# A change to a kernel

A Trainium2 kernel in Tile. Each change is traced through the code before it is run; then its result is given, and at the end why.

## The inputs

From the reference program:

~~~python
D_MODEL = 1024
BATCH = 1
SEQ = 512
DEPTH = 1
HEAD_DIM = 64
POOL_WINDOWS = (2, 4, 8, 16)
POOL_WIDTH = D_MODEL // 4
POOL_GROUP = POOL_WIDTH // len(POOL_WINDOWS)
RWKV_WIDTH = 3 * D_MODEL // 8
RWKV_HEADS = RWKV_WIDTH // HEAD_DIM
DECAY_LORA = 64
ICLR_LORA = 64
GATE_LORA = 128
VRES_LORA = 32
RWKV_GN_EPS = 64e-5
RWKV_COLS = 3 * RWKV_WIDTH + DECAY_LORA + ICLR_LORA + GATE_LORA
MLSTM_WIDTH = D_MODEL - POOL_WIDTH - RWKV_WIDTH
MLSTM_HEADS = MLSTM_WIDTH // HEAD_DIM
MLSTM_CONV = 4
MLSTM_CHUNK = 64
MLSTM_COLS = 4 * MLSTM_WIDTH + 2 * MLSTM_HEADS
D_MIX = POOL_WIDTH + RWKV_WIDTH + MLSTM_WIDTH
D_IN = POOL_WIDTH + RWKV_COLS + MLSTM_COLS
N_EXPERTS = 32
TOP_K = 4
D_FF = D_MODEL
SWIGLU_LIMIT = 7.0
SWIGLU_ALPHA = 1.702
MOE_BLOCK = 256
LN_EPS = 1e-5
DEEPNORM_ALPHA = (2 * DEPTH) ** 0.25
DEEPNORM_BETA = (8 * DEPTH) ** -0.25
kernel_name = 'hybrid_pool_rwkv7_mlstm_moe_deepnorm'
F32 = jnp.float32
~~~

The reference program's inputs, by name, type and shape:

~~~text
x: float32 [1, 512, 1024]
w_in: float32 [1, 1024, 3212]
pool_w: float32 [1, 4, 64, 64]
pool_scale: float32 [1, 256]
rwkv_mu: float32 [1, 1408]
rwkv_w0: float32 [1, 384]
rwkv_w2: float32 [1, 64, 384]
rwkv_a0: float32 [1, 384]
rwkv_a2: float32 [1, 64, 384]
rwkv_g2: float32 [1, 128, 384]
rwkv_kk_scale: float32 [1, 384]
rwkv_ka: float32 [1, 384]
rwkv_rk: float32 [1, 6, 64]
rwkv_lnx_g: float32 [1, 384]
rwkv_lnx_b: float32 [1, 384]
rwkv_v0: float32 [0, 384]
rwkv_v1: float32 [0, 1024, 32]
rwkv_v2: float32 [0, 32, 384]
mlstm_conv_w: float32 [1, 4, 768]
mlstm_conv_b: float32 [1, 768]
mlstm_b_i: float32 [1, 6]
mlstm_b_f: float32 [1, 6]
mlstm_norm_g: float32 [1, 384]
w_out: float32 [1, 1024, 1024]
ln1_g: float32 [1, 1024]
ln1_b: float32 [1, 1024]
router_w: float32 [1, 1024, 32]
router_b: float32 [1, 32]
w_gate_up: float32 [1, 32, 1024, 2048]
b_gate_up: float32 [1, 32, 2048]
w_down: float32 [1, 32, 1024, 1024]
b_down: float32 [1, 32, 1024]
ln2_g: float32 [1, 1024]
ln2_b: float32 [1, 1024]
~~~

## The kernel

This version passes the check below. Parts that the changes do not touch are left out, as marked.

~~~python
import math
from contextlib import ExitStack
import numpy as np
import concourse.bass as bass
import concourse.tile as tile
from concourse import mybir
import concourse._compat as _compat
def _warn_once_fixed(msg, *args, **kwargs):
    kwargs.pop("level", None)
_compat.warn_once_per_call_stack = _warn_once_fixed
_compat.log.warn_once_per_call_stack = _warn_once_fixed
try:
    bass.log.warn_once_per_call_stack = _warn_once_fixed
# ... lines 14 to 17 left out
BF = mybir.dt.bfloat16
# ... lines 19 to 21 left out
OP = mybir.AluOpType
AX = mybir.AxisListType
PSUM = bass.MemoryType.PSUM
DRAM = bass.MemoryType.DRAM
T, D, NT, NK = 512, 1024, 4, 8
NE, FF = 32, 1024
KAPPA = math.exp(-0.5)
ALPHA = 2.0 ** 0.25
CAP = 96
OB = 104
PADROWS = 128
CONST_W = {}
def _consts():
# ... lines 35 to 61 left out
    at, parts = {}, []
    n = 0
    for k, a in cols.items():
        at[k] = (n, a.shape[1])
# ... lines 66 to 72 left out
for _k, _c in PROWS:
# ... lines 74 to 81 stand in the diff
        self.ctx, self.tc, self.nc, self.a = ctx, tc, tc.nc, a
    def setup(self):
        nc, tc, a = self.nc, self.tc, self.a
        self.cp = cp = self.ctx.enter_context(tc.tile_pool(name="const", bufs=1))
        self.dp = self.ctx.enter_context(tc.tile_pool(name="dram", bufs=1, space=DRAM))
# ... lines 87 to 92 left out
        self.tab = self.dp.tile([NE * 512, 2], F32, name="tab")
        self.hd = self.dp.tile([T + PADROWS, D], F32, name="hd")
        self.yd = self.dp.tile([T + PADROWS, D], F32, name="yd")
    def params(self):
        nc, a, cp = self.nc, self.a, self.sp
        prow = cp.tile([NPR, 128], F32, name="prow")
        for key, src in (("mu", a["rwkv_mu"]), ("w0", a["rwkv_w0"]), ("a0", a["rwkv_a0"]),
                         ("kks", a["rwkv_kk_scale"]), ("ka", a["rwkv_ka"]), ("rk", a["rwkv_rk"]),
                         ("cw", a["mlstm_conv_w"]), ("cb", a["mlstm_conv_b"]), ("ps", a["pool_scale"])):
# ... lines 102 to 109 left out
        nc.vector.tensor_scalar(self.omm, self.col("mu", 0, 11), -1.0, 1.0, OP.mult, OP.add)
# ... lines 111 to 120 stand in the diff
        return self.ps.tile([128, 512], F32, name=tag, tag=tag, bufs=4 if tag == "ps" else 2)
    def split(self, src, hi, lo, eng=None):
        nc = self.nc
        nc.scalar.activation(hi, src, AF.Copy)
        return (eng or nc.vector).tensor_tensor(lo, src, hi, OP.subtract)
    def wtiles(self, k, n):
# ... lines 127 to 143 stand in the diff
        for k in range(NK):
# ... lines 145 to 148 left out
    def load_w(self, c0, n, m, eng=None):
        src = self.a["w_in"].rearrange("(k p) c -> p k c", p=128)
        out = []
        for q in range(0, NK, m):
            raw, hi, lo = self.wtiles(m, n)
# ... lines 154 to 157 left out
    def inproj_T(self, c0, eng=None):
# ... lines 159 to 161 left out
        for k in range(NK):
            xh, xl = self.xhi[k // 4][:, k % 4], self.xlo[k // 4][:, k % 4]
            hi, lo = w[k]
            nc.tensor.matmul(p, hi, xh, start=(k == 0), stop=False)
            nc.tensor.matmul(p, hi, xl, start=False, stop=False)
            nc.tensor.matmul(p, lo, xh, start=False, stop=(k == NK - 1))
# ... lines 168 to 187 stand in the diff
                    t = slice(i * 128, i * 128 + 128)
                    xh, xl = self.xhi[k // 4][:, k % 4, t], self.xlo[k // 4][:, k % 4, t]
                    nc.tensor.matmul(ps[i][:, :260], xh, hi, start=(k == 0), stop=False)
                    nc.tensor.matmul(ps[i][:, :260], xh, lo, start=False, stop=False)
                    nc.tensor.matmul(ps[i][:, :260], xl, hi, start=False, stop=(k == NK - 1))
# ... lines 193 to 199 stand in the diff
                    nc.scalar.activation(V[:, 5, 0:64], p[:, 60:124], AF.Copy)
                    nc.scalar.activation(self.so[:, i, 0:136], p[:, 124:260], AF.Tanh, scale=0.5)
                else:
                    nc.scalar.activation(self.so[:, i, 136:384], p[:, 0:248], AF.Tanh, scale=0.5)
                    nc.vector.tensor_tensor(self.gt[:, i], p[:, 248:260], bg, OP.add)
        nc.vector.tensor_scalar(self.so, self.so, 0.5, 0.5, OP.mult, OP.add)
        for i in range(NT):
# ... lines 207 to 218 stand in the diff
            nc.scalar.activation(x, p, AF.Identity, bias=self.col("cb", j), scale=self.col("cw", 18 + j))
            for s in range(1, 4):
                nc.vector.scalar_tensor_tensor(x[:, s:], p[:, :T - s], self.col("cw", 6 * (3 - s) + j), x[:, s:], OP.mult, OP.add)
            nc.scalar.activation(th, x, AF.Tanh, scale=0.5)
            nc.vector.scalar_tensor_tensor((self.q2 if j < 3 else self.k2)[j % 3], th, 1.0, x, OP.add, OP.mult)
    def ml_gates(self):
        nc = self.nc
        pi, pf = self.bank(), self.bank()
# ... lines 227 to 233 stand in the diff
        nc.scalar.activation(ig, pi[0:6], AF.Copy)
        nc.vector.tensor_copy(fg, pf[0:6])
        nc.scalar.activation(ab, fg, AF.Abs)
        nc.scalar.activation(ab, ab, AF.Exp, scale=-1.0)
        nc.scalar.activation(ab, ab, AF.Ln, bias=1.0)
        nc.vector.scalar_tensor_tensor(fg, fg, 0.0, ab, OP.min, OP.subtract)
        v4 = lambda x: x.rearrange("p (i t) -> p i t", i=4)
        nc.gpsimd.memset(one, 1.0)
        nc.gpsimd.memset(v4(one)[:, :, 0:1], 0.0)
        nc.gpsimd.memset(QT, 0.0)
        nc.vector.tensor_tensor_scan(g, one, fg, 0.0, OP.mult, OP.add)
        nc.vector.tensor_tensor_scan(m, fg, ig, 0.0, OP.add, OP.max)
        u = QT[0:6]
        nc.vector.tensor_tensor(u, ig, g, OP.subtract)
        nc.vector.tensor_tensor(w, g, m, OP.subtract)
        nc.sync.dma_start(self.wd, w)
        nc.vector.tensor_tensor(v4(QT[32:38]), v4(u), v4(w)[:, :, 127:128].to_broadcast([6, 4, 128]), OP.add)
        nc.vector.tensor_copy(QT[64:70, 0:128], w[:, 0:128])
        nc.vector.tensor_tensor(v4(QT[64:70])[:, 1:4], v4(w)[:, 1:4], v4(m)[:, 0:3, 127:128].to_broadcast([6, 3, 128]), OP.add)
        nc.vector.tensor_scalar(QT[96:102], m, -1.0, None, OP.mult)
        nc.scalar.activation(QT[32:38], QT[32:38], AF.Exp)
        nc.scalar.activation(QT[64:70], QT[64:70], AF.Exp)
        nc.scalar.activation(QT[96:102], QT[96:102], AF.Exp)
        wl = ab[:, 0:4]
        nc.vector.tensor_copy(wl, v4(QT[64:70])[:, :, 127])
        p = self.bank()
        for j in range(3):
            nc.tensor.matmul(p[:, 4 * j:4 * j + 4], self.c["sel"][0:6, j * 128:j * 128 + 128], wl, start=True, stop=True)
        self.cdec = self.sp.tile([128, 3, 4], F32, name="cdec")
        nc.vector.tensor_copy(self.cdec, p[:, :12].rearrange("p (j i) -> p j i", j=3))
        p = self.bank()
        for i in range(NT):
            nc.tensor.transpose(p[:, i * 128:i * 128 + 128], QT[:, i * 128:i * 128 + 128], self.ident)
        self.Q = self.sp.tile([128, 4, 4, 6], F32, name="Q")
        nc.vector.tensor_copy(self.Q, p.rearrange("p (i q r) -> p i q r", i=4, q=4)[:, :, :, 0:6])
        self.Cb = [z[:, 1536:1926].rearrange("p (j v) -> p j v", j=3) for z in self.sqk]
        self.CF = self.sV1[:, 1560:1950].rearrange("p (j v) -> p j v", j=3)
        for z in self.sqk:
            nc.gpsimd.memset(z[:, 1536:1926], 0.0)
# ... lines 273 to 279 stand in the diff
        y = s[:, 1542:1926].rearrange("p (h v) -> p h v", h=6)
        dn = s[:, 1926:1932]
        nc.sync.dma_start(DW, bass.AP(tensor=self.wd.tensor, offset=self.wd.offset + i * 128, ap=[[0, 128], [T, 6], [1, 128]]))
# ... lines 283 to 332 left out
        nc.gpsimd.tensor_tensor(s[:, 1542:1926], s[:, 1542:1926], self.so[:, i], OP.mult)
# ... lines 334 to 340 stand in the diff
        nc.vector.tensor_scalar(y.bitcast(I32), v.bitcast(I32), 1, None, OP.logical_shift_right)
        nc.vector.tensor_scalar(y.bitcast(I32), y.bitcast(I32), -1, 0x5F3759DF, OP.mult, OP.add)
        for _ in range(3):
# ... lines 344 to 346 left out
    def head_norm(self, src, dst, eps):
        nc, sm = self.nc, self.sp
        st = sm.tile([128, 6, 6], F32, name="bst", bufs=2)
# ... lines 350 to 357 left out
        for h in range(6):
# ... lines 359 to 376 stand in the diff
            for step in range(2 + 2 * j):
                rows = slice(64, 128) if step == 1 + 2 * j else slice(0, 128)
                s = tmp[:, 512 * (1 + step % 3):512 * (2 + step % 3)]
                nc.vector.tensor_copy(s[rows, 0:n], src[rows, 0:n])
                nc.vector.tensor_tensor(s[rows, n:], src[rows, n:], src[rows, :T - n], OP.add)
                if step == 2 * j:
                    low = s
                src = s
                n *= 2
            for rows, x in ((slice(0, 64), low), (slice(64, 128), s)):
                nc.vector.tensor_tensor(d[rows, 0:16], x[rows, 0:16], c["rc"][rows, 16 * j:16 * j + 16], OP.mult)
                nc.vector.tensor_tensor(d[rows, 0:16], d[rows, 0:16], u[rows, 0:16], OP.subtract)
# ... lines 389 to 402 stand in the diff
        nc.scalar.dma_start(self.g2t, self.a["rwkv_g2"])
        self.wdad, self.gd = s[:, 768:1280], s[:, 1280:1792]
        self.one = self.sp.tile([128, 4, 129], BF, name="one")
        nc.gpsimd.memset(self.one, 1.0)
        nc.gpsimd.memset(self.one[:, :, 0:1], 0.0)
        self.shift_mix(self.inproj_T(1408), 9, self.wdad)
        nc.scalar.activation(self.wdad[0:64], self.wdad[0:64], AF.Tanh)
# ... lines 410 to 416 stand in the diff
        self.Sb = [sh[:, 768 + q * 384:1152 + q * 384].rearrange("p (j v) -> p j v", j=3) for q in range(2)]
        nc.gpsimd.memset(sh[:, 768:1536], 0.0)
        self.SF = sh[:, 1536:1728].rearrange("p (j v) -> p j v", j=3)
# ... lines 420 to 426 stand in the diff
                self.lnxg = s[:, 1536:1920]
                self.bcast(self.lnxg, self.a["rwkv_lnx_g"], 384)
            self.R += [s[:, 768 * i:768 * i + 768].rearrange("p (h c) -> p h c", h=6) for i in range(2)]
        self.bon = self.sp.tile([128, NT, 3, 2], F32, name="bon")
        self.bonT = self.sp.tile([128, 512], F32, name="bonT")
        nc.gpsimd.memset(self.bonT, 0.0)
# ... lines 433 to 447 stand in the diff
        v4 = lambda x: x.rearrange("p (i t) -> p i t", i=4)
# ... lines 449 to 458 left out
        nc.scalar.activation(E, cs, AF.Exp, scale=-KAPPA)
        nc.scalar.activation(Ei, cs, AF.Exp, scale=KAPPA)
# ... lines 461 to 465 left out
        self.p_ins = th_ins
        nc.scalar.activation(kk, k, AF.Square, scale=self.col("kks", j))
# ... lines 468 to 481 left out
        rt = self.rt[j]
# ... lines 483 to 489 left out
        cj = slice(j * 128, j * 128 + 128)
# ... lines 491 to 506 left out
        for i in range(NT - 1):
            nc.tensor.matmul(p[:, i * 128:i * 128 + 128], ktt[:, i * 128:i * 128 + 128], self.Vt[:, i, cj], start=True, stop=True)
        for hh in range(2):
            rr = slice(64 * hh, 64 * hh + 64)
            nc.vector.tensor_copy(self.H[rr, j, 0:3], p[rr, :384].rearrange("p (i v) -> p i v", i=3)[:, :, rr])
# ... lines 512 to 518 stand in the diff
                p = self.bank()
# ... lines 520 to 532 left out
            nc.scalar.activation(self.R[i][:, 2 * j:2 * j + 2, 64:128], p[:, 0:128].rearrange("p (h v) -> p h v", h=2), AF.Copy)
# ... lines 534 to 584 stand in the diff
        nc.scalar.activation(self.bon, p.rearrange("p (i j h) -> p i j h", i=NT, j=4)[:, :, 0:3, 0:2], AF.Copy)
# ... lines 586 to 610 stand in the diff
        p = self.bank()
# ... lines 612 to 614 left out
        p = self.bank()
# ... lines 616 to 635 stand in the diff
            p = self.bank()
# ... lines 637 to 640 left out
        if i < NT - 1:
# ... lines 642 to 649 left out
            for hh in range(2):
                r = slice(64 * hh, 64 * hh + 64)
                src = self.SF[r] if i else self.H[r, :, 0]
                nc.vector.tensor_tensor(self.SF[r], p[r, :384].rearrange("p (j v) -> p j v", j=3)[:, :, r], src, OP.add)
                nc.vector.tensor_tensor(sn[r, :, r], self.SF[r], self.Fs[r, :, i].unsqueeze(2).to_broadcast([64, 3, 64]), OP.mult)
        py = self.bank()
        for j in range(3):
            if i:
                nc.tensor.matmul(py[:, j * 128:j * 128 + 128], self.rt[j][:, i * 128:i * 128 + 128], st[:, j], start=True, stop=False)
# ... lines 659 to 670 stand in the diff
        nc.scalar.activation(g, p[:, :384], AF.Copy)
# ... lines 672 to 680 left out
    def prod3(self, o, x, w, first, last):
        nc = self.nc
        nc.tensor.matmul(o, x[0], w[0], start=first, stop=False)
        nc.tensor.matmul(o, x[0], w[1], start=False, stop=False)
# ... lines 685 to 703 stand in the diff
            ps = [self.bank("pi" if i < 2 else "pm") for i in range(NT)]
# ... lines 705 to 711 stand in the diff
            for i in range(NT):
                r = self.res[i][:, c0:c0 + 512]
# ... lines 714 to 720 stand in the diff
                raw = self.wp.tile([128, WC], F32, name="wraw", tag="wraw", bufs=self.wbufs["wraw"])[:, :512]
                nc.sync.dma_start(raw, self.a["w_out"][k * 128:k * 128 + 128, 512 * z:512 * z + 512])
# ... lines 723 to 736 stand in the diff
        self.bcast(self.rb, self.a["router_b"], NE)
    def layer_norm(self, sm, r, g, b):
        nc = self.nc
        st = sm.tile([128, 2, 6], F32, name="lst", bufs=2)
# ... lines 741 to 752 left out
    def out_second(self, i, mixr):
        nc, sp, c = self.nc, self.sp, self.c
        mr = [self.wp.tile([128, WC], F32R, name=nm, tag=nm, bufs=self.wbufs[nm])[:, :384].rearrange("p (k t) -> p k t", k=3) for nm in ("whi", "wlo")]
# ... lines 756 to 761 left out
        for half in range(2):
            cs = slice(512 * half, 512 * half + 512)
            p = self.bank("pi")
            for q in range(3):
                self.prod3(p, [z[:, q] for z in mr], self.wo[q][half], q == 0, q == 2)
# ... lines 767 to 773 stand in the diff
            p = self.bank("pm")
# ... lines 775 to 777 left out
        nc.scalar.activation(ah, r, AF.Copy, scale=ALPHA)
# ... lines 779 to 794 left out
        rt = sp.tile([128, 32], F32, name="rt", bufs=2)
# ... lines 796 to 817 left out
        for k in range(4):
            st = nc.gpsimd.indirect_dma_start(out=self.tab, out_offset=bass.IndirectOffsetOnAxis(ap=di[:, k:k + 1], axis=0),
# ... lines 820 to 823 left out
    def routing_setup(self):
        nc, sp, c = self.nc, self.sp, self.c
# ... lines 826 to 830 left out
        mb = sp.tile([128, NT, NE], BF, name="mkb")
# ... lines 832 to 838 stand in the diff
        nc.gpsimd.dma_start(self.tab.rearrange("(e s) c -> e (s c)", e=NE), s[0:NE, 0:1024])
# ... lines 840 to 842 left out
# ... lines 843 to 852 stand in the diff
# ... lines 853 to 860 left out
        self.gate = cp.tile([128, 3 * NE], F32, name="gate")
# ... lines 862 to 873 left out
    def moe_pools(self, ctx):
        tc = self.tc
        self.nchunk = 0
        self.mw = ctx.enter_context(tc.tile_pool(name="moe", bufs=1, reuse_waits="tile"))
        self.ring = ctx.enter_context(tc.tile_pool(name="ring", bufs=1, reuse_waits="tile"))
        self.mps = ctx.enter_context(tc.tile_pool(name="mps", bufs=1, space=PSUM))
    def moe_biases(self):
        nc, a = self.nc, self.a
        self.bg = [self.mw.tile([128, 512], F32R, name=f"bg{q}") for q in range(2)]
# ... lines 883 to 888 left out
        nc.scalar.dma_start(t[:, 512:768], bass.AP(tensor=b.tensor, offset=b.offset, ap=[[1024, NE], [256, 4], [1, 256]]))
# ... lines 890 to 914 stand in the diff
# ... lines 915 to 918 left out
    def expert_xT(self, e, x):
# ... lines 920 to 928 left out
        bt = self.mw.tile([128, 768], F32, name="bt", bufs=2)
# ... lines 930 to 963 left out
        col = slice(g * NE + e, g * NE + e + 1)
        o = self.mw.tile([128, 256], F32, name="eo", bufs=6)
        nc.vector.tensor_tensor(o, p, bt[:, 512:768], OP.add)
        nc.scalar.activation(o, o, AF.Copy, scale=self.gate[:, col])
# ... lines 968 to 972 left out
        ps = [self.dn_bank() for _ in range(3)]
# ... lines 974 to 1010 left out
    def overflow(self):
        nc, tc = self.nc, self.tc
        most = nc.values_load(self.mxi[0:1, 0:1], min_val=0, max_val=T)
        with tc.If(most > CAP):
            with ExitStack() as ctx:
                pool = ctx.enter_context(tc.tile_pool(name="ov", bufs=1))
                wp = ctx.enter_context(tc.tile_pool(name="ovw", bufs=4))
# ... lines 1018 to 1034 left out
        bb = pool.tile([1, 3 * D], F32, name="obb")
# ... lines 1036 to 1072 left out
    def tail(self, out):
        nc, tc, a = self.nc, self.tc, self.a
        with tc.tile_pool(name="tail", bufs=1, reuse_waits="tile") as tp:
# ... lines 1076 to 1085 left out
def trunk(tc, a, out):
    nc = tc.nc
# ... lines 1088 to 1110 stand in the diff
                t.rwkv_base()
                t.rwkv_base_out()
                w = [t.rwkv_inv(i) for i in range(NT)]
# ... lines 1114 to 1120 stand in the diff
                    t.out_second(i, t.rwkv_post(i, w[i]))
                t.tables()
# ... lines 1123 to 1143 left out
~~~

## The check

Each version is built for the chip and then run in the instruction-level simulator with its race detector on. The run must end, and the outputs must be finite and agree with the reference within bounds. A version can fail by a data race, a semaphore race, a deadlock, NaN or inf, wrong values, a read of memory that it has not written, or a refusal by the build. The simulator fills memory that was never written with NaN and refuses most reads of bytes that still belong to an earlier tile. Tile gives a tile its slot at its first write; tiles of one tag take their slots in the order in which the code first writes them, while other ready work may be reordered; a deadlock over slots is found when the kernel is built.

## Change 1, to the kernel above

~~~diff
--- before.py
+++ after.py
@@ -74,8 +74,7 @@
     PAT[_k] = _n
     _n += _c
 NPR = _n
-SLOT = 2048
-TSLOT = 2064
+SLOTS = {"x": (2048, 4), "r": (2048, 10), "t": (2064, 4), "v": (2048, 3)}
 WC = 520
 class Trunk:
     def __init__(self, ctx, tc, a):
@@ -111,10 +110,9 @@
         self.half = cp.tile([128, 9], F32, name="half")
         for i, key in enumerate(("w0", "a0", "ka")):
             nc.vector.tensor_scalar(self.half[:, 3 * i:3 * i + 3], self.col(key, 0, 3), 0.5, None, OP.mult)
-    def slot(self, name, dt=F32):
-        return self.gp.tile([128, SLOT], dt, name=name, tag="g", bufs=self.nslot)
-    def tslot(self, name, tag="t"):
-        return self.tp.tile([128, TSLOT], F32, name=name, tag=tag, bufs=4 if tag == "t" else 1)
+    def slot(self, tag, name, dt=F32):
+        n, bufs = SLOTS[tag]
+        return (self.vp if tag == "v" else self.gp).tile([128, n], dt, name=name, tag=tag, bufs=bufs)
     def col(self, key, j, n=1):
         return self.pc[:, PAT[key] + j:PAT[key] + j + n]
     def bank(self, tag="ps"):
@@ -127,17 +125,17 @@
         return [self.wp.tile([128, WC], dt, name=nm, tag=nm, bufs=self.wbufs[nm])[:, :k * n].rearrange("p (k c) -> p k c", k=k)
                 for nm, dt in (("wraw", F32), ("whi", F32R), ("wlo", F32R))]
     def bcast(self, t, src, n):
-        self.nc.scalar.dma_start(t, bass.AP(tensor=src.tensor, offset=src.offset, ap=[[0, 128], [1, n]]))
+        return self.nc.scalar.dma_start(t, bass.AP(tensor=src.tensor, offset=src.offset, ap=[[0, 128], [1, n]]))
     def load_x(self):
         nc = self.nc
-        self.xhi = [self.slot(f"xhi{q}", F32R)[:, :2048].rearrange("p (k t) -> p k t", k=4) for q in range(2)]
-        self.xlo = [self.slot(f"xlo{q}", F32R)[:, :2048].rearrange("p (k t) -> p k t", k=4) for q in range(2)]
+        self.xhi = [self.slot("x", f"xhi{q}", F32R)[:, :2048].rearrange("p (k t) -> p k t", k=4) for q in range(2)]
+        self.xlo = [self.slot("x", f"xlo{q}", F32R)[:, :2048].rearrange("p (k t) -> p k t", k=4) for q in range(2)]
         xs = [None] * NT
         for half in range(2):
             c = slice(512 * half, 512 * half + 512)
             for i in range(NT):
                 if half == 0 and i % 2 == 0:
-                    x = self.tslot(f"xraw{i}")
+                    x = self.slot("t", f"xraw{i}")
                 if half == 0:
                     xs[i] = x[:, (i % 2) * 1024:(i % 2) * 1024 + 1024]
                 nc.sync.dma_start(xs[i][:, c], self.a["x"][i * 128:(i + 1) * 128, c])
@@ -168,20 +166,19 @@
         return p
     def ml_vo(self):
         nc = self.nc
-        s = self.sV1 = self.slot("V1")
+        s = self.sV1 = self.slot("t", "V1")
         self.V1 = s[:, :1560].rearrange("p (i h v) -> p i h v", i=NT, h=6)
-        nc.gpsimd.memset(self.V1[:, :, :, 64:65], 1.0)
-        s = self.slot("so")
+        self.after(nc.gpsimd.memset(self.V1[:, :, :, 64:65], 1.0), self.base_ins)
+        s = self.slot("t", "so")
         self.so = s[:, :1536].rearrange("p (i c) -> p i c", i=NT)
         self.gt = s[:, 1536:1584].rearrange("p (i c) -> p i c", i=NT)
         bg = s[:, 1584:1596]
         self.normg = s[:, 1596:1980]
-        self.bcast(self.normg, self.a["mlstm_norm_g"], 384)
-        self.bcast(bg[:, 0:6], self.a["mlstm_b_i"], 6)
-        self.bcast(bg[:, 6:12], self.a["mlstm_b_f"], 6)
+        for t, n, w in ((self.normg, "mlstm_norm_g", 384), (bg[:, 0:6], "mlstm_b_i", 6), (bg[:, 6:12], "mlstm_b_f", 6)):
+            self.after(self.bcast(t, self.a[n], w), self.base_ins)
         for q in range(3):
             w = self.load_w(2432 + 260 * q, 260, 2)
-            ps = [self.bank(("pi" if i < 2 else "pm") if q == 1 else "ps") for i in range(NT)]
+            ps = [self.bank("pi" if i < 2 else "pm") for i in range(NT)]
             for k in range(NK):
                 hi, lo = w[k]
                 for i in range(NT):
@@ -193,7 +190,7 @@
             for i in range(NT):
                 p, V = ps[i], self.V1[:, i]
                 if q == 0:
-                    nc.scalar.activation(V[:, 0:4, 0:64], p[:, :256].rearrange("p (h v) -> p h v", h=4), AF.Copy)
+                    self.after(nc.scalar.activation(V[:, 0:4, 0:64], p[:, :256].rearrange("p (h v) -> p h v", h=4), AF.Copy), self.base_ins)
                     nc.vector.tensor_copy(V[:, 4, 0:4], p[:, 256:260])
                 elif q == 1:
                     nc.scalar.activation(V[:, 4, 4:64], p[:, 0:60], AF.Copy)
@@ -207,12 +204,11 @@
             nc.gpsimd.tensor_tensor(self.so[:, i], self.so[:, i], self.normg, OP.mult)
     def ml_qk(self):
         nc = self.nc
-        qs, ks = self.sqk = self.slot("qs"), self.slot("ks")
+        qs, ks = self.sqk = self.slot("v", "qs"), self.slot("v", "ks")
         self.q2 = [qs[:, j * 512:j * 512 + 512] for j in range(3)]
         self.k2 = [ks[:, j * 512:j * 512 + 512] for j in range(3)]
+        tmp = self.slot("v", "cv")
         for j in range(6):
-            if j % 2 == 0:
-                tmp = self.tslot("cv")
             p = self.inproj_T(1664 + 128 * j)
             x = tmp[:, (j % 2) * 1024:(j % 2) * 1024 + 512]
             th = tmp[:, (j % 2) * 1024 + 512:(j % 2) * 1024 + 1024]
@@ -227,7 +223,7 @@
         for i in range(NT):
             nc.tensor.transpose(pi[0:6, i * 128:i * 128 + 128], self.gt[:, i, 0:6], self.ident)
             nc.tensor.transpose(pf[0:6, i * 128:i * 128 + 128], self.gt[:, i, 6:12], self.ident)
-        s1, s2 = self.tslot("ga"), self.tslot("gb")
+        s1, s2 = self.slot("x", "ga"), self.slot("x", "gb")
         ig, fg, ab, g = (s1[0:6, q * 512:q * 512 + 512] for q in range(4))
         m, w, one = (s2[0:6, q * 512:q * 512 + 512] for q in range(3))
         QT = s2[:, 1536:2048]
@@ -273,7 +269,7 @@
     def ml_chunk(self, i, st):
         nc, c = self.nc, self.c
         t = slice(i * 128, i * 128 + 128)
-        s = self.tslot("mlc", "m")
+        s = self.slot("v", "mlc")
         DW = s[:, 0:768].rearrange("p (h t) -> p h t", h=6)
         hn = s[:, 768:1158].rearrange("p (h v) -> p h v", h=6)
         ke = s[:, 1158:1542].rearrange("p (h v) -> p h v", h=6)
@@ -334,7 +330,10 @@
         p = self.bank("pm")
         for k in range(3):
             nc.tensor.transpose(p[:, k * 128:k * 128 + 128], s[:, 1542 + k * 128:1670 + k * 128], self.ident)
+        if i == 0:
+            self.mm = self.slot("t", "mm")[:, :1536].rearrange("p (k t) -> p k t", k=3)
         self.ml_ins = nc.scalar.activation(self.mm[:, :, t], p[:, :384].rearrange("p (k t) -> p k t", k=3), AF.Copy)
+        self.after(self.ml_ins, self.base_ins)
         return sn
     def rsqrt(self, y, v, t):
         nc = self.nc
@@ -359,18 +358,16 @@
             nc.scalar.activation(dst[:, h], src[:, h], AF.Identity, bias=rs[:, 3, h:h + 1], scale=rs[:, 1, h:h + 1])
     def pool(self):
         nc, c = self.nc, self.c
-        s0 = self.tslot("pbd")
+        s0 = self.slot("v", "pbd")
         bd = s0[:, 0:256].rearrange("p (j c) -> p j c", j=2)
         nc.gpsimd.memset(bd, 0.0)
         for g in range(4):
             r = slice(64 * (g % 2), 64 * (g % 2) + 64)
             nc.scalar.dma_start(bd[r, g // 2, r], self.a["pool_w"][g])
-        s = self.slot("mmT")
-        self.mm = s[:, :1536].rearrange("p (k t) -> p k t", k=3)
-        self.yp = [s[:, 1536:2048], self.sp.tile([128, 512], F32, name="yp")]
+        self.yp = self.sp.tile([128, 512], F32, name="yp")
         for j in range(2):
             p = self.inproj_T(128 * j)
-            tmp = self.tslot("ptmp")
+            tmp = self.slot("v", "ptmp")
             u, d = tmp[:, 0:512], s0[:, 512 + 512 * j:1024 + 512 * j]
             nc.scalar.activation(u, p, AF.Copy)
             src, s, n = u, None, 1
@@ -389,14 +386,16 @@
                 nc.vector.scalar_tensor_tensor(d[rows, 16:], x[rows, 16:], c["rp"][rows, j:j + 1], u[rows, 16:], OP.mult, OP.subtract)
             p = self.bank()
             nc.tensor.matmul(p, bd[:, j], d, start=True, stop=True)
-            nc.scalar.activation(self.yp[j], p, AF.Copy, scale=self.col("ps", j))
+            for i in range(NT):
+                t = slice(i * 128, i * 128 + 128)
+                nc.scalar.activation(self.yp[:, t] if j else self.M[i][3], p[:, t], AF.Copy, scale=self.col("ps", j))
     def shift_mix(self, p, j, dst):
         nc = self.nc
         nc.scalar.activation(dst, p, AF.Copy, scale=self.omm[:, j:j + 1])
         nc.vector.scalar_tensor_tensor(dst[:, 1:], p[:, :T - 1], self.col("mu", j), dst[:, 1:], OP.mult, OP.add)
     def rwkv_lora(self):
         nc = self.nc
-        s = self.slot("lora")
+        s = self.slot("r", "lora")
         self.w2t, self.g2t = s[:, 0:384], s[:, 384:768]
         nc.scalar.dma_start(self.w2t[0:64], self.a["rwkv_w2"])
         nc.scalar.dma_start(self.w2t[64:128], self.a["rwkv_a2"])
@@ -410,7 +409,7 @@
         self.shift_mix(self.inproj_T(1536), 10, self.gd)
         nc.scalar.activation(self.gd, self.gd, AF.Tanh, scale=0.5)
         nc.vector.tensor_scalar(self.gd, self.gd, 0.5, 0.5, OP.mult, OP.add)
-        sv, sb, sh = self.slot("Vt"), self.slot("Bt"), self.slot("H")
+        sv, sb, sh = self.slot("r", "Vt"), self.slot("r", "Bt"), self.slot("r", "H")
         self.Vt = sv[:, :1536].rearrange("p (i c) -> p i c", i=NT)
         self.Bt = sb[:, :1536].rearrange("p (i c) -> p i c", i=NT)
         self.H = sh[:, 0:768].rearrange("p (j i v) -> p j i v", j=3, i=NT)
@@ -420,7 +419,7 @@
         self.rt = [sv[:, 1536:2048], sb[:, 1536:2048]]
         self.R = []
         for q in range(2):
-            s = self.slot(f"R{q}")
+            s = self.slot("r", f"R{q}")
             if q == 0:
                 self.rt.append(s[:, 1536:2048])
             else:
@@ -433,15 +432,15 @@
         self.Fs = self.sp.tile([128, 3, NT], F32, name="Fs")
         self.M = []
         for i in range(NT):
-            s = self.slot(f"M{i}")
+            s = self.slot("r", f"M{i}")
             self.M.append((s[:, 0:768].rearrange("p (h t) -> p h t", h=6), s[:, 768:1536].rearrange("p (h t) -> p h t", h=6),
-                           s[:, 1536:1920]))
+                           s[:, 1536:1920], s[:, 1920:2048]))
     def rwkv_prep(self, j):
         nc, c = self.nc, self.c
         h = self.half
         def proj(n):
             return self.inproj_T(256 + {"r": 0, "k": 384, "v": 768}[n] + 128 * j, nc.gpsimd if j else None)
-        s1, s2 = self.tslot("t1"), self.tslot("t2")
+        s1, s2 = self.slot("t", "t1"), self.slot("t", "t2")
         cs, E, Ei, sg = (s1[:, q * 516:q * 516 + 516].rearrange("p (i t) -> p i t", i=4) for q in range(4))
         th, k, kk, nr = (s2[:, q * 512:q * 512 + 512] for q in range(4))
         kt, at, bt, u = s1[:, 0:512], s1[:, 1548:2060], nr, kk
@@ -512,7 +511,7 @@
         for i in range(NT):
             ti = slice(i * 128, i * 128 + 128)
             tm = self.sp.tile([128, 2, 2, 128], F32, name="mkv", bufs=2)
-            mab, mrb, yrk = self.M[i]
+            mab, mrb, yrk, _ = self.M[i]
             for hh in range(2):
                 hd = 2 * j + hh
                 rows = slice(64 * hh, 64 * hh + 64)
@@ -534,51 +533,59 @@
             nc.scalar.activation(yrk[:, cj], p[:, 128:256], AF.Copy)
     def rwkv_base(self):
         nc = self.nc
-        sa, sb = self.tslot("ba"), self.tslot("bb")
-        f = lambda s, q: s[0:96, q * 1024:q * 1024 + 1024].rearrange("p (a b) -> p a b", a=32)
-        mb, xb, pr, xt = f(sa, 0), f(sa, 1), sb[0:96, 0:1024], f(sb, 1)
-        md, xd, xtd = (self.dp.tile([96, 32, 32], F32, name=n) for n in ("md", "xd", "xtd"))
+        sa, sb = self.slot("t", "ba"), self.slot("t", "bb")
+        mb, xb = (sa[0:96, q * 1024:q * 1024 + 1024].rearrange("p (a b) -> p a b", a=32) for q in range(2))
+        pr = sb[0:96, 0:256]
+        v24 = lambda x: x.rearrange("p (n t) -> p n t", n=24)
+        dc, xtc, xc = sb[:, 1280:2048], v24(sb[:, 512:1280]), v24(sb[:, 1280:2048])
+        md, xd = (self.dp.tile([128, 24, 32], F32, name=n) for n in ("md", "xd"))
+        quad = lambda z: z.rearrange("(q s) n t -> q n s t", q=4)
         for i in range(NT):
             for q in range(4):
-                b, o = 32 * q, i * 24 + q * 6
-                nc.sync.dma_start(md[o:o + 6].rearrange("h s t -> s h t"), self.M[i][0][b:b + 32, :, b:b + 32])
-        nc.sync.dma_start(mb, md)
-        self.after(nc.gpsimd.memset(xb, 0.0), self.p_ins)
+                b = slice(32 * q, 32 * q + 32)
+                src, dst = self.M[i][0][b, :, b], v24(dc)[b, 6 * i:6 * i + 6]
+                d = nc.gpsimd.tensor_copy(dst, src) if q % 2 else nc.scalar.activation(dst, src, AF.Copy)
+                self.after(d, self.p_ins)
+        nc.sync.dma_start(md, v24(dc))
+        nc.sync.dma_start(mb, quad(md))
+        self.base_ins = nc.gpsimd.memset(xb, 0.0)
+        self.after(self.base_ins, self.p_ins)
         nc.gpsimd.memset(sa[0:96, 1024:2048:33], 1.0)
         for t in range(31):
             v = pr[:, :(t + 1) * (31 - t)].rearrange("p (j s) -> p j s", j=t + 1)
             nc.vector.tensor_tensor(v, xb[:, 0:t + 1, t].unsqueeze(2).to_broadcast([96, t + 1, 31 - t]),
                                     mb[:, t, t + 1:].unsqueeze(1).to_broadcast([96, t + 1, 31 - t]), OP.mult)
             nc.vector.tensor_tensor(xb[:, 0:t + 1, t + 1:], xb[:, 0:t + 1, t + 1:], v, OP.add)
-        nc.scalar.activation(xt, xb.rearrange("p s t -> p t s"), AF.Copy)
-        self.base_out = (xb, xt, xd, xtd)
+        nc.sync.dma_start(quad(xd), xb)
+        nc.sync.dma_start(xtc, xd)
+        nc.vector.transpose(sb[:, 1280:2048], sb[:, 512:1280])
+        self.base_out = (xtc, xc)
     def after(self, ins, what):
         self.tc.add_manual_dep(ins.ins, what.ins.name, mybir.DependencyInfo(mybir.DependencyClass.NoSync, mybir.DependencyReason.DATA),
                                reason="storage")
     def rwkv_base_out(self):
         nc = self.nc
-        xb, xt, xd, xtd = self.base_out
-        nc.sync.dma_start(xd, xb)
-        nc.scalar.dma_start(xtd, xt)
+        xtc, xc = self.base_out
         self.XT, self.X = [], []
-        sx = self.slot("X")
-        self.after(nc.gpsimd.memset(sx[:, :1536], 0.0), self.m_ins)
-        self.lnxb = sx[:, 1536:1920]
+        sx = self.slot("x", "X")
+        self.after(nc.gpsimd.memset(sx[0:64, :1536], 0.0), self.m_ins)
+        self.lnxb = self.w2t
         self.bcast(self.lnxb, self.a["rwkv_lnx_b"], 384)
         for q2 in range(2):
-            s1 = self.tslot("XT")
+            s1 = self.slot("x", "XT")
             self.after(nc.gpsimd.memset(s1[:, :1536], 0.0), self.m_ins)
             for ii in range(2):
                 i = 2 * q2 + ii
                 XT = s1[:, ii * 768:ii * 768 + 768].rearrange("p (h t) -> p h t", h=6)
                 X = sx[:, i * 384:i * 384 + 384].rearrange("p (h t) -> p h t", h=6)
                 for q in range(4):
-                    b, o = 32 * q, i * 24 + q * 6
-                    bx = b % 64
-                    nc.sync.dma_start(XT[b:b + 32, :, b:b + 32], xd[o:o + 6].rearrange("h s t -> s h t"))
-                    nc.scalar.dma_start(X[b:b + 32, :, bx:bx + 32], xtd[o:o + 6].rearrange("h s t -> s h t"))
+                    b = slice(32 * q, 32 * q + 32)
+                    nc.scalar.activation(XT[b, :, b], xtc[b, 6 * i:6 * i + 6], AF.Copy)
+                    if q < 2:
+                        nc.gpsimd.tensor_copy(X[b, :, b], xc[b, 6 * i:6 * i + 6])
                 self.XT.append(XT)
                 self.X.append(X)
+        self.yb = self.slot("x", "YB")
         p = self.bank()
         for i in range(NT):
             nc.tensor.transpose(p[:, i * 128:i * 128 + 128], self.bonT[:, i * 128:i * 128 + 128], self.ident)
@@ -586,25 +593,26 @@
     def rwkv_inv(self, i):
         nc = self.nc
         X, XT, M, R = self.X[i], self.XT[i], self.M[i][0], self.R[i]
-        s = self.tslot(f"W{i}", "m" if i == 2 else "t")
-        W = s[:, 0:768].rearrange("p (k h c) -> p k h c", k=2, h=6)
-        AT = s[:, 768:1152].rearrange("p (j t) -> p j t", j=3)
-        U = s[:, 1152:1536].rearrange("p (h v) -> p h v", h=6)
-        YB = s[:, 1536:1920].rearrange("p (h v) -> p h v", h=6)
+        xtc, xc = (z[:, 6 * i:6 * i + 6] for z in self.base_out)
+        W = R.rearrange("p h c -> p (h c)").rearrange("p (k h c) -> p k h c", k=2, h=6)
+        m = M.rearrange("p h t -> p (h t)")
+        AT = m[:, 0:384].rearrange("p (j t) -> p j t", j=3)
+        U = m[:, 384:768].rearrange("p (h v) -> p h v", h=6)
+        YB = self.yb[:, 384 * i:384 * i + 384].rearrange("p (h v) -> p h v", h=6)
         YA = YB[:, :, 0:32]
         for b in (0, 64):
             lo, hi = slice(b, b + 32), slice(b + 32, b + 64)
             p = self.bank()
             for h in range(6):
-                nc.tensor.matmul(p[hi, h * 32:h * 32 + 32], M[lo, h, hi], X[lo, h, 0:32], start=True, stop=True)
+                nc.tensor.matmul(p[hi, h * 32:h * 32 + 32], M[lo, h, hi], xc[lo, h], start=True, stop=True)
             nc.vector.tensor_copy(YA[hi], p[hi, :192].rearrange("p (h s) -> p h s", h=6))
             p = self.bank()
-            p2 = self.bank()
             for h in range(6):
-                nc.tensor.matmul(p[lo, h * 32:h * 32 + 32], YA[hi, h], XT[hi, h, hi], start=True, stop=True)
+                nc.tensor.matmul(p[lo, h * 32:h * 32 + 32], YA[hi, h], xtc[hi, h], start=True, stop=True)
             if b == 0:
+                p2 = self.bank()
                 for h in range(6):
-                    nc.tensor.matmul(p2[hi, h * 32:h * 32 + 32], XT[hi, h, hi], YA[hi, h], start=True, stop=True)
+                    nc.tensor.matmul(p2[hi, h * 32:h * 32 + 32], xtc[hi, h], YA[hi, h], start=True, stop=True)
                 nc.scalar.activation(X[hi, :, 0:32], p2[hi, :192].rearrange("p (h s) -> p h s", h=6), AF.Copy)
             nc.vector.tensor_copy(XT[lo, :, hi], p[lo, :192].rearrange("p (h s) -> p h s", h=6))
         lo, hi = slice(0, 64), slice(64, 128)
@@ -616,20 +624,24 @@
         for h in range(6):
             nc.tensor.matmul(p[lo, h * 64:h * 64 + 64], YB[hi, h], XT[hi, h, hi], start=True, stop=True)
         nc.vector.tensor_copy(XT[lo, :, hi], p[lo, :384].rearrange("p (h s) -> p h s", h=6))
+        ps = [self.bank() for _ in range(2)]
+        for h in range(6):
+            nc.tensor.matmul(ps[h // 3][:, h % 3 * 128:h % 3 * 128 + 128], XT[:, h], R[:, h], start=True, stop=True)
         for g in range(2):
-            p = self.bank()
-            for h in range(3):
-                nc.tensor.matmul(p[:, h * 128:h * 128 + 128], XT[:, 3 * g + h], R[:, 3 * g + h], start=True, stop=True)
-            nc.scalar.activation(W[:, :, 3 * g:3 * g + 3], p[:, :384].rearrange("p (h k s) -> p k h s", h=3, k=2), AF.Copy)
+            src = ps[g][:, :384].rearrange("p (h k s) -> p k h s", h=3, k=2)
+            if g:
+                nc.vector.tensor_copy(W[:, :, 3 * g:3 * g + 3], src)
+            else:
+                nc.scalar.activation(W[:, :, 3 * g:3 * g + 3], src, AF.Copy)
         p = self.bank()
         for j in range(3):
             nc.tensor.transpose(p[:, j * 128:j * 128 + 128], W[:, 0, 2 * j:2 * j + 2], self.ident)
-        nc.vector.tensor_copy(AT, p[:, :384].rearrange("p (j t) -> p j t", j=3))
-        return W, AT, U, s
+        self.inv_ins = nc.vector.tensor_copy(AT, p[:, :384].rearrange("p (j t) -> p j t", j=3))
+        return W, AT, U, R.rearrange("p h c -> p (h c)")
     def rwkv_chain(self, i, st, w):
         nc = self.nc
-        W, AT, U, s = w
-        yf = s[:, 1536:1920]
+        W, AT, U, _ = w
+        yrk = self.M[i][2]
         if i == 0:
             U = W[:, 1]
         else:
@@ -659,12 +671,12 @@
             for hh in range(2):
                 h = 2 * j + hh
                 nc.tensor.matmul(py[:, h * 64:h * 64 + 64], self.M[i][1][:, h], U[:, h], start=(i == 0), stop=(i == 0 or hh == 1))
-        nc.vector.tensor_tensor(yf, py[:, :384], self.M[i][2], OP.add)
+        nc.vector.tensor_tensor(yrk, py[:, :384], yrk, OP.add)
         return sn
     def rwkv_post(self, i, w):
         nc = self.nc
         s = w[3]
-        g, b, yf = s[:, 0:384], s[:, 384:768], s[:, 1536:1920]
+        g, b, yf = s[:, 0:384], s[:, 384:768], self.M[i][2]
         v6 = lambda x: x.rearrange("p (h v) -> p h v", h=6)
         p = self.bank()
         nc.tensor.matmul(p[:, :384], self.gd[:, i * 128:(i + 1) * 128], self.g2t, start=True, stop=True)
@@ -685,19 +697,23 @@
         nc.tensor.matmul(o, x[1], w[0], start=False, stop=last)
     def out_first(self):
         nc = self.nc
-        sl = [self.slot(f"mix{q}", F32R) for q in range(3)]
+        sl = [self.slot("v", f"mix{q}", F32R) for q in range(3)]
         mix = {}
-        for n, (k, src) in enumerate([(0, self.yp[0]), (1, self.yp[1])] + [(5 + q, self.mm[:, q]) for q in range(3)]):
-            hi, lo = ([sl[z // 4][:, z % 4 * 512:z % 4 * 512 + 512] for z in (2 * n, 2 * n + 1)])
-            self.after(nc.scalar.activation(hi, src, AF.Copy), self.m_ins)
-            nc.gpsimd.tensor_tensor(lo, src, hi, OP.subtract)
+        for n, k in enumerate((0, 1, 5, 6, 7)):
+            hi, lo = (sl[z // 4][:, z % 4 * 512:z % 4 * 512 + 512] for z in (2 * n, 2 * n + 1))
+            for t in ([slice(i * 128, i * 128 + 128) for i in range(NT)] if k == 0 else [slice(0, 512)]):
+                src = self.M[t.start // 128][3] if k == 0 else self.yp if k == 1 else self.mm[:, k - 5]
+                self.after(nc.scalar.activation(hi[:, t], src, AF.Copy), self.ml_ins)
+                nc.gpsimd.tensor_tensor(lo[:, t], src, hi[:, t], OP.subtract)
             mix[k] = (hi, lo)
         self.res = []
         for q in range(2):
-            s = self.slot(f"res{q}")
+            s = self.slot("x", f"res{q}")
             for j in range(2):
                 r = s[:, j * 1024:j * 1024 + 1024]
-                self.after(nc.scalar.dma_start(r, self.a["x"][(2 * q + j) * 128:(2 * q + j + 1) * 128]), self.m_ins)
+                d = nc.scalar.dma_start(r, self.a["x"][(2 * q + j) * 128:(2 * q + j + 1) * 128])
+                self.after(d, self.inv_ins)
+                self.after(d, self.ml_ins)
                 self.res.append(r)
         for half in range(2):
             c0 = 512 * half
@@ -705,7 +721,7 @@
             for k in (0, 1, 5, 6, 7):
                 raw, hi, lo = self.wtiles(1, 512)
                 nc.sync.dma_start(raw[:, 0], self.a["w_out"][k * 128:k * 128 + 128, c0:c0 + 512])
-                self.split(raw, hi, lo)
+                self.split(raw, hi, lo, nc.gpsimd)
                 for i in range(NT):
                     t = slice(i * 128, i * 128 + 128)
                     self.prod3(ps[i], [z[:, t] for z in mix[k]], [hi[:, 0], lo[:, 0]], k == 0, k == 7)
@@ -714,7 +730,7 @@
                 self.gate_ins = nc.vector.scalar_tensor_tensor(r, r, ALPHA, ps[i], OP.mult, OP.add)
     def out_second_weights(self):
         nc = self.nc
-        s = [self.slot(f"wo{q}", F32R) for q in range(3)]
+        s = [self.slot("x" if q < 2 else "t", f"wo{q}", F32R) for q in range(3)]
         self.wo = [[(s[q][:, 512 * z:512 * z + 512], s[q][:, 1024 + 512 * z:1536 + 512 * z]) for z in range(2)] for q in range(3)]
         for z in range(2):
             for q, k in enumerate((2, 3, 4)):
@@ -723,14 +739,12 @@
                 hi, lo = self.wo[q][z]
                 self.after(nc.scalar.activation(hi, raw, AF.Copy), self.gate_ins)
                 nc.gpsimd.tensor_tensor(lo, raw, hi, OP.subtract)
-        s = self.slot("ln1")
+        s = self.slot("t", "ln1")
         self.lng, self.lnb = s[:, 0:1024], s[:, 1024:2048]
-        self.ring_ins = []
         for t, n in ((self.lng, "ln1_g"), (self.lnb, "ln1_b")):
             src = self.a[n]
             d = nc.scalar.dma_start(t, bass.AP(tensor=src.tensor, offset=src.offset, ap=[[0, 128], [1, D]]))
             self.after(d, self.gate_ins)
-            self.ring_ins.append(d)
         self.rw = self.sp.tile([128, NK, NE], F32, name="rw")
         nc.scalar.dma_start(self.rw, self.a["router_w"].rearrange("(k p) e -> p k e", p=128))
         self.rb = self.sp.tile([128, NE], F32, name="rb")
@@ -767,7 +781,7 @@
             nc.vector.tensor_tensor(r[:, cs], p, r[:, cs], OP.add)
         self.layer_norm(sp, r, self.lng, self.lnb)
         nc.scalar.dma_start(self.hd[t], r)
-        s = self.tslot("hT")
+        s = self.slot("t", "hT")
         hT = s[:, 0:1024].rearrange("p (k t) -> p k t", k=NK)
         ah = s[:, 1024:2048]
         for q in range(2):
@@ -832,7 +846,7 @@
         self.mk = [m[:, i] for i in range(NT)]
         self.mkb = [mb[:, i] for i in range(NT)]
         self.tabw = []
-        s = self.tslot("tabi")
+        s = self.slot("v", "tabi")
         v = s[0:NE, 0:1024].rearrange("p (s c) -> p s c", c=2)
         nc.gpsimd.iota(v[:, :, 0], pattern=[[0, 4], [1, 128]], base=T, channel_multiplier=0, allow_small_or_imprecise_dtypes=True)
         nc.gpsimd.memset(v[:, :, 1], 0.0)
@@ -843,10 +857,10 @@
     def tables(self):
         nc, sp, cp, c = self.nc, self.sp, self.cp, self.c
         tt = sp.tile([NE, CAP, 2], F32, name="tt")
-        nc.sync.dma_start(tt, self.tab.rearrange("(e s) c -> e s c", e=NE)[:, 0:CAP])
-        rep = self.tslot("rep")[0:NE, :2 * 512].rearrange("p (z g q t) -> p z g q t", z=2, g=4, q=4)
+        nc.scalar.dma_start(tt, self.tab.rearrange("(e s) c -> e s c", e=NE)[:, 0:CAP])
+        rep = self.slot("t", "rep")[0:NE, :2 * 512].rearrange("p (z g q t) -> p z g q t", z=2, g=4, q=4)
         for q in range(4):
-            nc.vector.tensor_copy(rep[:, :, 0:3, q], tt.rearrange("p (g t) c -> p c g t", g=3))
+            self.ring_ins = nc.vector.tensor_copy(rep[:, :, 0:3, q], tt.rearrange("p (g t) c -> p c g t", g=3))
         tk = sp.tile([NE, CAP], F32, name="tk")
         nc.vector.tensor_copy(tk, tt[:, :, 0])
         p = self.bank()
@@ -890,25 +904,28 @@
         self.split(t[:, 0:512], *self.bg)
         self.split(t[:, 512:768], *self.bd)
     def chunk(self):
-        n = self.nchunk % (self.nslot + self.nring)
+        n = self.nchunk % (18 + self.nring)
+        tag = "r" if n < 10 else "t" if n < 14 else "x" if n < 18 else "e"
         self.nchunk += 1
-        if n < self.nslot:
-            return self.slot("wc")
-        return self.ring.tile([128, 2048], F32, name="wc", tag="wc", bufs=self.nring)
+        if tag == "e":
+            w = self.ring.tile([128, 2048], F32, name="wc", tag="wc", bufs=self.nring)
+        else:
+            w = self.slot(tag, "wc")[:, 0:2048]
+        return w, self.m_ins if tag == "r" else self.ring_ins
     def expert_load(self, e):
         nc, a = self.nc, self.a
         g, d = [], []
         for k in range(NK):
-            w = self.chunk()
+            w, gate = self.chunk()
             i = nc.sync.dma_start(w, a["w_gate_up"][e, k * 128:(k + 1) * 128])
             if e < 2:
-                self.after(i, self.ring_ins[-1])
+                self.after(i, gate)
             g.append(w.rearrange("p (s c f) -> p c s f", s=2, c=4))
         for k in range(0, NK, 2):
-            w = self.chunk()
+            w, gate = self.chunk()
             i = nc.sync.dma_start(w.rearrange("p (k c) -> p k c", k=2), a["w_down"][e, k * 128:(k + 2) * 128].rearrange("(k p) c -> p k c", p=128))
             if e < 2:
-                self.after(i, self.ring_ins[-1])
+                self.after(i, gate)
             d += [w[:, 0:1024], w[:, 1024:2048]]
         return g, d
     def expert_gather(self, e):
@@ -1088,23 +1105,16 @@
     with ExitStack() as ctx:
         t = Trunk(ctx, tc, a)
         t.setup()
-        t.nslot, t.nring, t.wbufs = 16, 3, dict(wraw=2, whi=3, wlo=3)
+        t.nring, t.wbufs = 1, dict(wraw=2, whi=3, wlo=3)
         with ExitStack() as c0:
             t.gp = c0.enter_context(tc.tile_pool(name="gp", bufs=1))
             with ExitStack() as c1:
                 t.sp = c1.enter_context(tc.tile_pool(name="small", bufs=1))
                 t.wp = c1.enter_context(tc.tile_pool(name="wp", bufs=1))
-                t.tp = c1.enter_context(tc.tile_pool(name="tp", bufs=1))
+                t.vp = c1.enter_context(tc.tile_pool(name="vp", bufs=1))
                 t.ps = c1.enter_context(tc.tile_pool(name="psum", bufs=1, space=PSUM))
                 t.params()
                 t.load_x()
-                t.pool()
-                t.ml_vo()
-                t.ml_qk()
-                t.ml_gates()
-                st = None
-                for i in range(NT):
-                    st = t.ml_chunk(i, st)
                 t.rwkv_lora()
                 for j in range(3):
                     t.rwkv_prep(j)
@@ -1114,7 +1124,14 @@
                 st = None
                 for i in range(NT):
                     st = t.rwkv_chain(i, st, w[i])
+                t.pool()
                 t.routing_setup()
+                t.ml_qk()
+                t.ml_vo()
+                t.ml_gates()
+                st = None
+                for i in range(NT):
+                    st = t.ml_chunk(i, st)
                 t.out_first()
                 t.out_second_weights()
                 for i in range(NT):
~~~

### Trace

1. The diff, in order:
 - `SLOTS` replaces the single 16-slot tag by x (4 slots), r (10) and t (4) in `gp`, and v (3) in the new pool `vp`.
 - `slot` takes the tag; `bcast` returns its instruction.
 - `load_x`: xhi0, xhi1, xlo0, xlo1 take x; the raw tiles take t.
 - `ml_vo`: V1 and so in t, gated on `base_ins`; all three trips use banks pi, pi, pm, pm.
 - `ml_qk`: qs, ks and one `cv` in v. `ml_gates`: ga, gb in x. `ml_chunk`: mlc in v, mm in t.
 - `pool`: pbd and two ptmp in v; yp half goes to `M[i][3]`.
 - `rwkv_lora` and M: tag r. `rwkv_prep`: t1, t2 in t.
 - `rwkv_base`: ba, bb in t, DRAM layout [128, 24, 32], a DVE transpose.
 - `rwkv_base_out`: X, XT, XT, YB in x. `rwkv_inv`: W over R, AT and U over M.
 - `rwkv_chain` and `rwkv_post` keep yf in `M[i][2]`.
 - `out_first`, `out_second_weights`, `tables`, `chunk`: new tags and gates.
 - `trunk`: `pool`, `ml_qk`, `ml_vo`, `ml_gates` and `ml_chunk` move behind `rwkv_chain`.

2. Space. x 32768 + r 81920 + t 4·8256 = 33024 give 147712 bytes in `gp`, and v adds 24576: 172288 per partition. Before: 16·8192 + 5·8256 = 172352. The trunk shrinks by 64 bytes. In the expert phase `gp` grows by 16640 and the ring shrinks by 16384: 256 bytes more. The left-out tiles make the full sum impossible to form; growth is tiny.

3. Rewritten base. `md` is [128, 24, 32]. `quad` views it as (q n) s t, 96 rows of 32 by 32, which matches `mb` of 96 partitions. Row index 6i+h within each q matches `v24(dc)[b, 6 * i:6 * i + 6]`. All 24 columns are written by NT = 4 trips of 6. `dc` spans 1280:2048 = 768 = 24·32. `xc` is that same range, written later by the transpose after `md` has been read; Tile orders the overlap. The transpose acts on 32×32 blocks, as the Trainium skill states for VectorE, so each [s, t] block flips in place. This closes. `pr` of 256 columns: the maximum of (t+1)(31−t) is 16·16 = 256 at t = 15. Exact fit.

4. W over R: the matmuls into both `ps` banks read all of R before either copy writes W, and the two banks are allocated together. The copies read only PSUM. No stale read there.

5. x tag. Question: when does X get a slot? Tile order in x: xhi0, xlo0, xhi1, xlo1 fill all four. X, XT, XT and YB come next, and each needs one of the four released. A release depends on every accessor. The readers of xhi and xlo after `load_x` are the `inproj_T` calls and the `ml_vo` matmuls `nc.tensor.matmul(ps[i][:, :260], xh, hi, ...)`. After the change these include `pool`, `ml_qk` (six calls) and `ml_vo`, all written after `rwkv_inv` and `rwkv_chain`. So YB, the fourth, can be written only when the last `ml_vo` product has read x. Other ready work may move ahead, so this is possible only if those projections need nothing from the inverse.

6. PSUM tag ps. `rwkv_inv(0)`: the first bank takes `M[lo, h, hi]` times `xc[lo, h]`, needing no X. Then `nc.vector.tensor_copy(YA[hi], ...)` writes `self.yb`, which waits by step 5. The second `p = self.bank()` is first written by a matmul reading `YA[hi, h]`, so it waits too. Tiles of one tag are first written in code order, so every later ps tile waits behind it, whichever slots are free.

7. `pool`, now behind them. Its block product is `p = self.bank()` followed by `nc.tensor.matmul(p, bd[:, j], d, start=True, stop=True)`; the default tag is ps. Hence it waits for all ps tiles of `rwkv_inv` and `rwkv_chain`. Both `bd` and `d` lie in `s0`, the tile pbd, so pbd is not released until then.

8. v tag, three slots. Order: pbd, ptmp, ptmp, tabi (from `routing_setup`), then in `ml_qk` cv (written by the first activation into x), qs (first `q2` write), ks (first `k2` write at j = 3). With pbd held, two slots circulate: both ptmp free up after d, tabi after its DMA, then cv and qs occupy them. Both live on: cv to j = 5, qs into `ml_chunk`. ks can only have pbd's slot. So the write of `k2[0]` at j = 3 waits on pbd.

9. Can the projections still finish without ks? Trip j = 3: x and th go to the second half of cv; the `k2` write that reads them is stuck. Trip j = 4 uses the first half, whose j = 2 readers are done. Trip j = 5 writes x to the second half again and must wait for j = 3's stuck read, so its projection bank is not drained. The tag used in `inproj_T` is on a left-out line. If it is pi (two banks), `ml_vo` q = 0 asks for two pi banks and gets only one. If pm, the same holds for its two pm banks. If ps, `pool`'s own projection already waits by step 6. With 4 + 2 + 2 banks filling all eight, no fourth tag of `bank` fits.

10. Closing the circle: `ml_vo`'s matmuls wait for j = 5's bank, which waits for ks, which waits for pbd, which waits for the ps bank of `pool`, which waits behind `rwkv_inv`'s second bank, which waits for YA in YB, which waits for xlo/xhi to be released by `ml_vo`. Every link is a slot or data dependence or the code order of first writes within a tag; no reordering removes one. In the earlier version `pool` and `ml_qk` stood before the inverse, so no such chain existed.

11. Remaining places, briefly. `out_first` gates on `ml_ins`, `inv_ins`: both are set earlier in code. `chunk` covers 10 + 4 + 4 + 1 tiles. `lnxb = self.w2t` has 384 columns on 128 partitions, after its rwkv readers. Nothing there is met sooner than step 10.

12. Forecast: the slot cycle of step 10 holds on every schedule and is found when the kernel is built, ahead of any value or race. A deadlock is expected.

Verdict before the run: it deadlocks (chance of passing: 10 in 100).

### Result

The version deadlocked.

~~~text
DeadlockException: Deadlock detected!
Tile X_1208 (needed by I-1209, InstMemset from kernel.py::571) is waiting for a slot of tag 'x' of pool 'gp' (bufs=4); all of that tag's slots are held by xhi0_103, xhi1_104, xlo0_105, xlo1_106.
Tile wc_3816 (needed by I-3817, InstDMACopy from kernel.py::920) is waiting for a slot of tag 'r' of pool 'gp' (bufs=10); all of that tag's slots are held by Bt_262, H_263, M0_272, M1_273, M2_274, M3_275, R0_265, R1_266, Vt_261, lora_173.
Tile ks_1749 (needed by I-2468, InstMemset from kernel.py::268) is waiting for a slot of tag 'v' of pool 'vp' (bufs=3); all of that tag's slots are held by cv_1750, pbd_1614, qs_1748.
Tile pi_2040 (needed by I-2046, InstMatmult from kernel.py::187) is waiting for a slot of tag 'pi' (without tag= or offset=, a tile's tag is its name) of pool 'psum' (bufs=2); all of that tag's slots are held by pi_1978, pi_2039.
Tile wraw_2153 (needed by I-2156, InstDMACopy from kernel.py::152) is waiting for a slot of tag 'wraw' (without tag= or offset=, a tile's tag is its name) of pool 'wp' (bufs=2); all of that tag's slots are held by wraw_2033, wraw_2147.
Tile whi_2034 (needed by I-2037, InstActivation from kernel.py::122) is waiting for a slot of tag 'whi' (without tag= or offset=, a tile's tag is its name) of pool 'wp' (bufs=3); all of that tag's slots are held by whi_2016, whi_2022, whi_2028.
If the tiles on a line above must be live at the same time, raise bufs= for their tag or give some of them another tag.
  line 1157, in kernel: with tile.TileContext(nc) as tc:
~~~

## Trying a fix

Steps 5 to 10 found this ring: X_1208 waits for xhi0_103 to xlo1_106, ks_1749 for pbd_1614, pi_2040 behind pi_1978. Only `pool`'s `bank()` still queues behind the inverse in ps; pi, whose later pi_2039 was granted, is demonstrably clear.

~~~diff
--- before.py
+++ after.py
@@ -385,5 +385,5 @@
                 nc.vector.tensor_tensor(d[rows, 0:16], d[rows, 0:16], u[rows, 0:16], OP.subtract)
                 nc.vector.scalar_tensor_tensor(d[rows, 16:], x[rows, 16:], c["rp"][rows, j:j + 1], u[rows, 16:], OP.mult, OP.subtract)
-            p = self.bank()
+            p = self.bank("pi")
             nc.tensor.matmul(p, bd[:, j], d, start=True, stop=True)
             for i in range(NT):
~~~

The block product no longer waits for YB, so pbd frees a v slot for ks, `ml_qk` drains pi_1978, and `ml_vo` can release x for X, both XT and YB. Each projection and product fit the two pi banks, and no byte is added. What remains is risk the deadlock hid: left-out bank tags in `rwkv_chain`, later t and x turnover, and values of the rewritten base. These look sound where printed, so passing is likelier than not. Chance of passing: 72 in 100.

The patched version was refused by the build.

~~~text
ValueError: Unable to balance aps with more than 3 dims for APs ba_1119 and md_1121 with shapes [96, 32, 1, 32] and [4, 24, 32, 32]; aps [[2064, 96], [32, 32], [1, 1], [1, 32]] and [[24576, 4], [32, 24], [768, 32], [1, 32]]
  Generated at kernel.py:550
  line 1157, in kernel: with tile.TileContext(nc) as tc:
~~~

### A second try, on top of the first

The first fault is gone: no slot cycle is reported, and a fault it hid now shows. The message concerns `nc.sync.dma_start(mb, quad(md))`. `mb`, in ba_1119, has 96 partitions of 32 by 32; `quad(md)` has shape [4, 24, 32, 32] with steps 24576 = 32·768, 32, 768 and 1. Row 24q + n cannot fold q and n into one step on the DRAM side, since 24·32 = 768 is not 24576. Four dimensions remain, and balancing takes three. The change's `quad` introduced this, and `nc.sync.dma_start(quad(xd), xb)` repeats it with the sides swapped. A repair can fix q per transfer: partitions 24q to 24q + 23 against DRAM rows 32q to 32q + 31, three dimensions each. Both places are split into four transfers; layout and order of values stay.

~~~diff
--- before.py
+++ after.py
@@ -540,5 +540,5 @@
         dc, xtc, xc = sb[:, 1280:2048], v24(sb[:, 512:1280]), v24(sb[:, 1280:2048])
         md, xd = (self.dp.tile([128, 24, 32], F32, name=n) for n in ("md", "xd"))
-        quad = lambda z: z.rearrange("(q s) n t -> q n s t", q=4)
+        quad = lambda z, q: z[32 * q:32 * q + 32].rearrange("s n t -> n s t")
         for i in range(NT):
             for q in range(4):
@@ -548,5 +548,6 @@
                 self.after(d, self.p_ins)
         nc.sync.dma_start(md, v24(dc))
-        nc.sync.dma_start(mb, quad(md))
+        for q in range(4):
+            nc.sync.dma_start(mb[24 * q:24 * q + 24], quad(md, q))
         self.base_ins = nc.gpsimd.memset(xb, 0.0)
         self.after(self.base_ins, self.p_ins)
@@ -557,5 +558,6 @@
                                     mb[:, t, t + 1:].unsqueeze(1).to_broadcast([96, t + 1, 31 - t]), OP.mult)
             nc.vector.tensor_tensor(xb[:, 0:t + 1, t + 1:], xb[:, 0:t + 1, t + 1:], v, OP.add)
-        nc.sync.dma_start(quad(xd), xb)
+        for q in range(4):
+            nc.sync.dma_start(quad(xd, q), xb[24 * q:24 * q + 24])
         nc.sync.dma_start(xtc, xd)
         nc.vector.transpose(sb[:, 1280:2048], sb[:, 512:1280])
~~~

Each transfer now pairs [24, 32, 32] with [24, 32, 32] and steps of 32, 768, 1 in DRAM, so nothing needs a fourth dimension. Four of them cover all 96 partitions and all 128 rows; Tile makes later reads wait for every part. The six added DMAs take no space but may shift the schedule. Values and races of the reordered trunk have not yet been exercised, which is the main remaining risk. Chance of passing: 73 in 100.

The patched version passed the check.

The run confirms both patches together: the slot ring is gone and both DRAM moves build; not run on a chip. The second patch was not run without the first. The patch cures both faults and keeps the change's order of stages. The product now shares the pi banks with the projections. The first cause's "Only `pool`'s `bank()`" is too strong: `ml_gates` also takes ps banks behind the inverse, outside the ring. Nor does the message show pi clear: pi_1978 and pi_2039 hold both its banks, and pi_2040 waits; the grant of pi_2039 shows only that tag pi had moved past `pool` without the inverse.

## Why change 1 failed

The first rule is Tile's: a tag's tiles are first written in code order, as the check states, and a slot comes free only after the last use of the tile that holds it. Before the change `pool`, `ml_vo` and `ml_qk` stood ahead of the inverse. The second is the build's: a transfer is balanced in at most three dimensions. The old `md` had 96 rows like `mb`, so a plain copy sufficed.

On a chip. The build stops while the instructions are being ordered, so no program exists and nothing reaches a chip.

The trace in hindsight. Steps 5 to 10 decided the first fault and hold: the x slots until `ml_vo`, the ps order behind YB, pbd in `pool`, ks in tag v, one pi bank short. For ks the message names a memset, not the j = 3 write of step 8; both need the same slot. Step 9 left open which tag `inproj_T` uses. That line is left out, and the first try's count of pi banks rests on it; pi_1978, numbered between the tiles of `ml_qk` and those of `ml_vo`, points to pi.

Step 3 missed the second fault. Its row counts are right, but its "(q n) s t" is false: `quad` keeps q and n as two dimensions, and their steps do not fold. So "This closes" did not ask whether one DMA can carry `quad(md)`, and `quad(xd)` has the same shape. Step 12 put the deadlock ahead of any value or race, and it also hid this refusal. The byte counts of step 2 recount correctly, and the patched version passed without touching them.

To carry over. When stages move behind others that share slot tags or PSUM tags, list per tag the first writes in code order and the last uses, and follow whether a tile's release needs a later tile of another tag that waits on it. When a DMA's layout changes, count the dimensions left after folding steps, besides matching rows.
